# A change to a kernel

A Trainium2 kernel in raw Bass. Each change is traced through the code before it is run; then its result is given, and at the end why.

## The inputs

From the reference program:

~~~python
D_MODEL = 1024
BATCH = 1
SEQ = 256
DEPTH = 1
HEAD_DIM = 64
SCALE = HEAD_DIM ** -0.5
NEG_INF = -1e30
EPS = 1e-6
A_GROUPS = ((128, 1), (512, 4), (2048, 16))
A_HEADS_PER_GROUP = 4
A_HEADS = A_HEADS_PER_GROUP * len(A_GROUPS)
A_WIDTH = A_HEADS * HEAD_DIM
A_OUT = A_HEADS_PER_GROUP * HEAD_DIM
A_BLOCK = max(w // d for w, d in A_GROUPS)
LRU_WIDTH = D_MODEL // 2
LRU_BLOCKS = 8
LRU_BLOCK_DIM = LRU_WIDTH // LRU_BLOCKS
CONV_WIDTH = 4
LRU_C = 8.0
C_HEADS = 8
C_WIDTH = C_HEADS * HEAD_DIM
MOBA_BLOCK = 256
MOBA_TOPK = 3
MOBA_Q_CHUNK = 32
REL_BUCKETS = 32
REL_MAX_DIST = 2048
REL_HEADS = A_HEADS + C_HEADS
FFN_HIDDEN = -(-8 * D_MODEL // (3 * 256)) * 256
IN_SIZES = (A_WIDTH, A_WIDTH, A_WIDTH, LRU_WIDTH, LRU_WIDTH, C_WIDTH, C_WIDTH, C_WIDTH, 3 * D_MODEL)
IN_COLS = sum(IN_SIZES)
DEPTH_2 = 2
ROPE_THETA = 10000.0
Q_BLOCK = 128
A_HEADS_2 = 8
A_KV_HEADS = 2
A_WINDOW = 128
B_HEADS = 4
IDX_HEADS = 4
IDX_DIM = 64
IDX_TOPK_MAX = 256
C_HEADS_2 = 4
C_NOPE = 64
def setup_inputs(seed=0):
    out = dict(first_inputs(seed))
    for name, value in second_inputs(seed + 1).items():
        if name != "x":
            out[name + "_2"] = value
    return out
def setup_inputs(seed=0):
    import zlib
    import numpy as np
    out = dict(_drawn_inputs(seed))
    spreads = {}
    factors = {'lru_ba': 8.0,
     'lru_bx': 6.514,
     'attn_sinks_2': 5.63,
     'c_q_norm_g_2': 4.216,
     'c_kv_norm_g_2': 8.0}
    for name, (base, spread) in spreads.items():
        noise = np.random.default_rng([zlib.crc32(name.encode()), seed]).standard_normal(out[name].shape)
        drawn = base * np.exp(spread * noise) if base else spread * noise
        out[name] = jnp.asarray(drawn.astype(out[name].dtype))
    for name, factor in factors.items():
        out[name] = (out[name] * factor).astype(out[name].dtype)
    return out
~~~

## The kernel

This version passes the check below. Parts that the changes do not touch are left out, as marked.

~~~python
import math
from contextlib import ExitStack
import numpy as np
import concourse.bass as bass
from concourse import mybir
F32 = mybir.dt.float32
F32R = mybir.dt.float32r
ALU = mybir.AluOpType
ACT = mybir.ActivationFunctionType
AX = mybir.AxisListType
P = 128
S = 256
TT = S // P
D = 1024
KD = D // P
NEG = -1e30
SEL = -3e38
HD = 64
A_HEADS, A_GROUPS, A_PER = 12, 3, 4
C_HEADS = 8
# ... lines 21 to 27 left out
SCALE = HD ** -0.5
# ... lines 29 to 39 left out
TW = 2048
# ... lines 41 to 48 left out
T_PA, T_PB, T_PC, T_WO = 31, 32, 34, 36
T_FFN = 40
FFN_E = FFN // 256
T_L = T_FFN + 3 * FFN_E
# ... lines 53 to 85 left out
        order.extend((kind, e, part) for part in range(parts_of(kind, e)))
# ... lines 87 to 111 left out
def moe_tile(l, kind, e, part=0):
# ... lines 113 to 129 left out
        for i, (kind, e, part) in enumerate(RAW_ORDER):
            if kind in "PQ":
                add(i % RAW, 4 if kind == "P" else 2, pair_at, pair_tile(l, kind, e, part))
# ... lines 133 to 149 left out
L_SINGLES = [(7, 512, 0), (9, 768, 1)]
L_SIZES = {J_UQ: 768, J_UKV: 512, J_RT: 128, **{2 * q + half: 4 * L_PAIRS[q][1] for q in range(3) for half in range(2)}}
# ... lines 152 to 157 stand in the diff
    d = np.maximum(dist, 0)
    df = np.maximum(d, 1).astype(np.float32)
# ... lines 160 to 163 left out
C_FOUR, C_UP, C_SLOT = 1152, 1280, 1408
SLOTS = 3 * P
C_ALL = C_SLOT + SLOTS
# ... lines 167 to 173 left out
    for dim, cc, ss in ((64, C_CC, C_SS), (32, C_CC16, C_SS16)):
# ... lines 175 to 196 left out
def spread(ap, at, n):
    dims = [list(x) for x in ap.ap]
    dims.insert(at, [0, n])
    return bass.AP(ap.tensor, ap.offset, dims)
# ... lines 201 to 207 left out
    def __init__(self, eng, sem, base=0, per=0, turn=0):
        self.eng, self.sem, self.base, self.per, self.turn, self.n = eng, sem, base, per, turn, 0
    def __call__(self, ins, apart=None):
# ... lines 211 to 218 left out
def build(nc, I, out):
    with ExitStack() as ctx:
        def sb(name, shape, dt=F32):
            return ctx.enter_context(nc.sbuf_tensor(name, shape, dt))
        def sem(name):
            return ctx.enter_context(nc.semaphore(name))
        ps = ctx.enter_context(nc.psum_tensor("ps", [P, 8, 512], F32))
# ... lines 226 to 228 left out
        whi = sb("whi", [P, 3, TW], F32R)
        wlo = sb("wlo", [P, 3, TW], F32R)
        act_both = sb("act_both", [P, KD, 2, S], F32R)
        act_hi, act_lo = act_both[:, :, 0, :], act_both[:, :, 1, :]
        mix_hi = sb("mix_hi", [P, 10, S], F32R)
        mix_lo = sb("mix_lo", [P, 10, S], F32R)
        hid_hi, hid_lo = mix_hi[:, 8:10, :], mix_lo[:, 8:10, :]
        hid2_hi, hid2_lo = mix_hi[:, 0:2, :], mix_lo[:, 0:2, :]
        x_tok = sb("x_tok", [P, TT, D])
        cst = sb("cst", [P, C_ALL])
# ... lines 239 to 245 left out
        ident = cst[:, C_ID:C_ID + P]
        def carve(at, *shape):
            n = int(np.prod(shape))
            assert at + n <= arena_w
            v = arena[:, at:at + n]
            if len(shape) == 2:
                return v.rearrange("p (a b) -> p a b", a=shape[0])
            if len(shape) == 3:
                return v.rearrange("p (a b c) -> p a b c", a=shape[0], b=shape[1])
            return v
        R1, R2, R3 = 0, 30 * 256, 50 * 256
# ... lines 257 to 267 left out
        diag2 = carve(R2 + 2048, TT, P)
# ... lines 269 to 356 left out
        pair_silu_at, pair_prod_at = pbuf[:, 0, 512:768], pbuf[:, 1, 512:768]
        relu_t = [pbuf[:, :, :].rearrange("p a b -> p (a b)")[:, 0:1024], pbuf[:, :, :].rearrange("p a b -> p (a b)")[:, 1024:1536]]
# ... lines 359 to 364 stand in the diff
            sm_at[0] += n
            assert sm_at[0] <= 360
# ... lines 367 to 370 left out
        rstd = tiny(2)
# ... lines 372 to 392 left out
        g_col = sb("g_col", [P, 3 * KD])
# ... lines 394 to 397 left out
        bias_dram = nc.dram_tensor("bias_rows", (20, 2 * S), F32, kind="Internal")
        raw_in = [sem(f"raw_in{i}") for i in range(RAW)]
        hi_made, lo_made, tile_used = sem("hi_made"), sem("lo_made"), sem("tile_used")
        ring_free, cols_half, first_rows = sem("ring_free"), sem("cols_half"), sem("first_rows")
        p_read = sem("p_read")
        lay_in, c2_in = sem("lay_in"), sem("c2_in")
        tok_ready = sem("tok_ready")
        tr_full, tr_hi, tr_lo = sem("tr_full"), sem("tr_hi"), sem("tr_lo")
        var_ready, rstd_ready = sem("var_ready"), sem("rstd_ready")
# ... lines 407 to 409 left out
        gate_sum, up_sum = sem("gate_sum"), sem("up_sum")
        pair_silu, pair_prod, pair_turned, pair_hidden, pair_used = (sem("pair_silu"), sem("pair_prod"), sem("pair_turned"),
                                                                     sem("pair_hidden"), sem("pair_used"))
# ... lines 413 to 418 stand in the diff
        prm_full, prm_sb = sem("prm_full"), sem("prm_sb")
        sc_full, l_ready, p_ready, pt_full, pt_ready, pv_full, o_ready = (
# ... lines 421 to 446 left out
        early_out, row_out = sem("early_out"), sem("row_out")
# ... lines 448 to 450 left out
        def apart(eng, semaphore, value):
            if isinstance(value, int):
                eng.wait_ge(semaphore, value)
                return
            with eng.register() as awaited:
# ... lines 456 to 465 stand in the diff
                heads = [g * A_PER + i for g in range(A_GROUPS)]
                w = S if t else P
                return dict(t=t, w=w, n=3, low=[x % 2 for x in heads], joint=True, par=u % 2, slot=u % 4, probs=u % 2 * 768, one_bank=False, scale=SCALE,
# ... lines 469 to 616 left out
                    n = pair_tile(l, "P", x, i)
# ... lines 618 to 652 left out
        def _(pool):
# ... lines 654 to 703 left out
            for l in range(LAYERS):
# ... lines 705 to 751 left out
                pool.wait_ge(ring_free, l * 8 + (N_COL + 8))
# ... lines 753 to 758 left out
        def _(pe):
            link = Chain(pe, pe_seq)
            def tile_ready(c, v=0):
                pe.wait_ge(lo_made, v * 3 + (c + 1))
            def three(o, ah, al, bh, bl, first, last):
                pe.matmul(o, ah, bh, start=first, stop=False)
                pe.matmul(o, ah, bl, start=False, stop=False)
                return pe.matmul(o, al, bh, start=False, stop=last)
            def cols_tile(c, v, bank, n, rows, parts=(0, 1)):
                tile_ready(c, v)
                s = c % 3
                wh = whi[:, s, 0:KD * n].rearrange("p (k c) -> p k c", k=KD)
                wl = wlo[:, s, 0:KD * n].rearrange("p (k c) -> p k c", k=KD)
                for part in parts:
                    m = slice(part * P, (part + 1) * P)
                    for k in range(KD):
                        f, g = k == 0, k == KD - 1
                        if rows:
                            o = ps[:, bank, part * 256:part * 256 + n]
                            last = three(o, act_hi[:, k, m], act_lo[:, k, m], wh[:, k, :], wl[:, k, :], f, g)
                        else:
                            o = ps[:, bank, part * 256:(part + 1) * 256]
# ... lines 781 to 804 stand in the diff
                    for i in range(4):
                        k = 4 * half + i
                        cols = src[:, t, half * 512:half * 512 + 512].rearrange("p (d j) -> p j d", j=4)[:, i, :] if by_four else \
                            src[:, t, k * P:(k + 1) * P]
                        x = pe.transpose(ps[:, first_bank + 2 * t + half, i * P:(i + 1) * P], cols, ident)
                    x.then_inc(tr_full, 1)
            def scores(u, n, lk):
                pe.wait_ge(l_ready, n - 1 if u["one_bank"] else n) if not (isinstance(n, int) and n == 0) else None
# ... lines 813 to 828 left out
            def keep_warm(bank, n, rows=idle_rows):
                for _ in range(n):
                    pe.matmul(ps[:, bank, :].rearrange("p (a b) -> p a b", a=2), rows[:, 0, 0:P], rows, start=True, stop=True)
# ... lines 832 to 860 left out
            pe.transpose(ps[:, 2, 0:KD], g_rows, ident[0:KD, 0:KD]).then_inc(gmix_full, 1)
            keep_warm(3, 6)
            for t in range(TT):
                pe.wait_ge(diag_set, t + 1)
                for k in range(KD):
                    o = ps[:, 4 + k // 2, (k % 2) * S + t * P:(k % 2) * S + (t + 1) * P]
# ... lines 867 to 878 stand in the diff
                wl = wlo[:, c % 3, :].rearrange("p (k c) -> p k c", k=KD)
                for part in parts:
                    m = slice(part * P, (part + 1) * P)
                    for k in range(KD):
                        if k:
                            pe.matmul(ps[:, bank + part, 0:256], wl[:, k, m], act_hi[:, k, :], start=False, stop=False)
                        x = pe.matmul(ps[:, bank + part, :].rearrange("p (a b) -> p a b", a=2), wh[:, k, m], act_both[:, k, :, :],
# ... lines 886 to 893 stand in the diff
                o = ps[:, 0, 0:256]
# ... lines 895 to 913 stand in the diff
                wl = wlo[:, s % 3, :].rearrange("p (k c) -> p k c", k=4)
                m = slice(t * P, (t + 1) * P)
# ... lines 916 to 920 left out
                if t:
                    x.then_inc(tile_used, 1)
            for s in range(N_COL):
# ... lines 924 to 926 left out
                if 9 <= s < 17:
                    pe.wait_ge(ring_free, 9)
# ... lines 929 to 931 left out
                paired = isinstance(COL_TILES[s], tuple)
# ... lines 933 to 939 stand in the diff
                    if COL_TILES[s][1] == 0:
                        pe.wait_ge(ring_free, s)
# ... lines 942 to 973 left out
                if s == 28:
                    pe.wait_ge(o_ready, 14)
                    pe.wait_ge(pt_ready, 14)
                    for q in range(6):
                        src = o_a[:, :, q * P:(q + 1) * P] if q < 2 else o_c[:, :, (q - 2) * P:(q - 1) * P]
# ... lines 979 to 982 left out
            def project(c, bank, kk, k0, t):
                wh = whi[:, c % 3, :].rearrange("p (k c) -> p k c", k=kk)
                wl = wlo[:, c % 3, :].rearrange("p (k c) -> p k c", k=kk)
# ... lines 986 to 999 left out
            pe.wait_ge(ring_free, N_COL - 1)
# ... lines 1001 to 1003 left out
            pe.wait_ge(ring_free, N_COL)
            project(T_PA, 0, 2, 0, 0).then_inc(tile_used, 1)
            pe.wait_ge(hb_lo, 1)
            for j in range(2):
                tile_ready(T_PB + j)
                project(T_PB + j, 4 + 2 * j, 4, 2, 0)
                project(T_PB + j, 5 + 2 * j, 4, 2, 1).then_inc(tile_used, 1)
            pe.wait_ge(p_read, 1)
            for j in range(2):
# ... lines 1013 to 1016 left out
                project(T_PC + j, 2 * j + 1, 4, 6, 1).then_inc(tile_used, 1)
            pe.wait_ge(p_read, 3)
            for j in range(4):
# ... lines 1020 to 1045 stand in the diff
                with pe.Fori(2, count) as e:
                    gate_up(c0 - 1, v0 + e, e)
                    down(c0 + 1, v0 + e, e, False, False)
                down(c0 + 3 * count - 1, v0, count, False, True)
            experts(T_FFN, 0, FFN_E)
            for l in range(LAYERS):
                v = l * (L_TILES // 3)
                lk = link
                def half_columns(q, half, t, each=None, rounded=None, remainders=None):
                    w = L_PAIRS[q][1]
                    n = T_L + 3 * v + 2 * q + half
                    wh, wl = (x[:, n % 3, 0:4 * w].rearrange("p (k c) -> p k c", k=4) for x in (whi, wlo))
                    o, m = ps[:, t, 0:w], slice(t * P, (t + 1) * P)
                    if rounded is None:
                        for i in range(4):
                            k = 4 * half + i
                            if each is not None:
                                each(k)
                            x = three(o, act_hi[:, k, m], act_lo[:, k, m], wh[:, i, :], wl[:, i, :], k == 0, k == KD - 1)
                        return x
                    rounded()
                    for i in range(4):
                        k = 4 * half + i
                        pe.matmul(o, act_hi[:, k, m], wh[:, i, :], start=k == 0, stop=False)
                        pe.matmul(o, act_hi[:, k, m], wl[:, i, :], start=False, stop=False)
                    remainders()
                    for i in range(4):
                        k = 4 * half + i
# ... lines 1074 to 1089 stand in the diff
                    keep_warm(2, 4)
                    turn(x_tok, 0, l * 8 - 4, first_bank=2)
                    for half in range(2):
                        tile_ready(T_L + half, v)
                        for t in range(TT):
# ... lines 1095 to 1097 left out
                            x = half_columns(0, half, t, None, lambda: pe.wait_ge(tr_hi, l * 12 + 2 * t + half - 3),
# ... lines 1099 to 1101 left out
                        x.then_inc(tile_used, 1)
# ... lines 1103 to 1108 left out
                def pairs(c0, n):
# ... lines 1110 to 1112 left out
                def pair_columns(q, half, t):
                    if half == 0:
                        pe.wait_ge(ring_free, l * 8 + (N_COL + 2 * q - 1 + t))
# ... lines 1116 to 1119 left out
                    if t == 1:
                        x.then_inc(tile_used, 1)
                def columns(i):
                    j, c0, bank = L_SINGLES[i]
                    pe.wait_ge(ring_free, l * 8 + (N_COL + 5 + i))
                    cols_tile(T_L + j, v, bank, 256, True)
                def up_queries():
# ... lines 1127 to 1130 left out
                    wh = whi[:, s, 0:768].rearrange("p (k c) -> p k c", k=2)
# ... lines 1132 to 1342 left out
                    n = pair_tile(l, "P", x, i)
# ... lines 1344 to 1459 left out
        def _(act):
# ... lines 1461 to 1469 left out
            def turned_hi(n, dst, first_bank):
                for t in range(TT):
                    for half in range(2):
                        act.wait_ge(tr_full, n * 4 + (2 * t + half + 1))
                        act.activation(dst[:, 4 * half:4 * half + 4, t * P:(t + 1) * P],
                                       ps[:, first_bank + 2 * t + half, :].rearrange("p (k c) -> p k c", k=4), ACT.Copy).then_inc(tr_hi, 1)
# ... lines 1476 to 1489 left out
            def probs_out(u, n):
# ... lines 1491 to 1494 left out
                act.activation(pt[:, 0:m], banks(2, 4)[:, 0:m], ACT.Copy).then_inc(pt_ready, 1)
            act.dma_start(ident, I["shape_consts"][:, 0:P]).then_inc(c_in, 16)
# ... lines 1497 to 1503 left out
            for k in range(KD):
                act.wait_ge(k_full, k // 2 + 1)
                x = act.activation(act_hi[:, k, :], ps[:, 4 + k // 2, (k % 2) * S:(k % 2 + 1) * S], ACT.Copy, scale=g_col[:, k:k + 1])
                if k % 2:
                    x.then_inc(k_hi, 1)
            def sum_squares(nth):
                for t in range(TT):
                    for half in range(2):
# ... lines 1512 to 1523 stand in the diff
                if t:
                    act.wait_ge(tile_used, s + 1)
                else:
                    act.wait_ge(first_rows, HALVES_DONE.index(s) + 1)
                if ct == 6:
                    dst = va[:, t, 0:512]
                elif ct == 17:
                    dst = vc[:, t, :]
                else:
# ... lines 1533 to 1535 left out
                    dst = gates[:, t, c:c + 512]
                act.activation(dst, ps[:, (s - 1 + t) % 2, :], ACT.Sigmoid if ct == 19 + 2 * G_NOW else ACT.Copy).then_inc(ring_free, 1)
            def evac(s):
# ... lines 1539 to 1543 left out
                act.wait_ge(tile_used, s + 1)
                src = ps[:, s % 2, :].rearrange("p (a b) -> p a b", a=2)
                if ct < 3:
                    dst = qa[:, 2 * ct:2 * ct + 2, :]
                elif ct < 6:
                    dst = ka[:, 2 * (ct - 3):2 * (ct - 3) + 2, :]
                elif ct < 9:
                    dst = va[:, :, (ct - 6) * 256:(ct - 5) * 256]
                elif ct < 11:
                    if ct == 9:
                        act.wait_ge(pad_zero, 1)
                        act.wait_ge(k_lo, 4)
                    dst = xbp[:, 2 * (ct - 9):2 * (ct - 9) + 2, 3:3 + S]
                elif ct < 13:
                    dst = gb[:, 2 * (ct - 11):2 * (ct - 11) + 2, :]
                elif ct < 15:
                    dst = qc[:, 2 * (ct - 13):2 * (ct - 13) + 2, :]
                elif ct < 17:
                    dst = kc[:, 2 * (ct - 15):2 * (ct - 15) + 2, :]
                if ct < 3 or 13 <= ct < 15:
                    dst = dst.rearrange("p a (t q) -> p (a t) q", q=P)
                    src = backward(src.rearrange("p a (t q) -> p (a t) q", q=P))
                act.activation(dst, src, ACT.Copy).then_inc(ring_free, 1)
            for s in range(N_COL):
# ... lines 1568 to 1596 left out
                if s == 24:
                    act.wait_ge(gelu_in, 1)
                    act.activation(gelu_t, gelu_t, ACT.Tanh, scale=0.7978845608028654).then_inc(gelu_tanh, 1)
# ... lines 1600 to 1615 left out
                if s in (29, 30):
                    if s == 29:
                        act.wait_ge(ring_free, 29)
# ... lines 1619 to 1622 left out
            act.activation(mix_hi[:, 2:6, :], xc, ACT.Copy).then_inc(hb_hi, 1)
# ... lines 1624 to 1627 left out
            for j in range(2):
                act.wait_ge(merged_turned, j + 1)
                act.activation(act_hi[:, 4 * j:4 * j + 4, :], banks(2 * j, 2 * j + 2).rearrange("p (k s) -> p k s", s=S), ACT.Copy)\
                    .then_inc(m_hi, 1)
            split_hi(T_WO + 2)
# ... lines 1633 to 1644 stand in the diff
                def hidden(e, c, v, dst=hid_hi):
                    act.wait_ge(t_ready, e + 1)
# ... lines 1647 to 1655 stand in the diff
                silu(1, c0 + 2, v0)
                split_hi(c0 + 6, v0)
                def body(e, last):
# ... lines 1659 to 1668 left out
                hidden(count - 1, None, 0, hid2_hi)
            experts(T_FFN, 0, FFN_E)
            for l in range(LAYERS):
# ... lines 1672 to 1680 stand in the diff
                act.dma_start(sinks, rows_of(I["attn_sinks_2"][l])).then_inc(lay_in, 16)
# ... lines 1682 to 1684 left out
                def evac_pair(q, t):
                    if t == 0:
                        act.wait_ge(cols_half, l * 3 + q + 1)
                    else:
                        act.wait_ge(tile_used, l * L_TILES + (T_L + 2 * q + 2))
                    c0, w = L_PAIRS[q]
                    dst, src = h[:, t, c0:c0 + w], ps[:, t, 0:w]
# ... lines 1692 to 1701 stand in the diff
                    for i, (dst, b0, n) in enumerate(pieces):
                        src = banks(bank, bank + 2)[0:k, b0 * P:(b0 + n) * P].rearrange("p (a b) -> p a b", b=S)
                        x = act.activation(dst, src, ACT.Copy)
                    x.then_inc(tb_free, 1)
                def split(j):
                    split_hi(T_L + j, v, L_SIZES.get(j, TW))
# ... lines 1708 to 1713 stand in the diff
                    split(3)
# ... lines 1715 to 1725 left out
                act.wait_ge(ring_free, l * 8 + (N_COL + 3))
# ... lines 1727 to 1732 left out
                act.wait_ge(ring_free, l * 8 + (N_COL + 4))
# ... lines 1734 to 1750 left out
                act.wait_ge(tile_used, l * L_TILES + (T_L + J_UQ + 1))
# ... lines 1752 to 1810 left out
                def silu(p):
                    e = MOE_SEQ[p]
                    for q in range(2 if wide(e) else 1):
                        j = first_product(p) + q
                        if wide(e) and q == 0:
                            act.wait_ge(m_gu, l * 4 + e + 1)
                        else:
                            act.wait_ge(tile_used, moe_used(l, "B", e))
                        act.activation(silu_at[j % 2], ps[:, GU_BANKS[j % 2], 0:256], ACT.Silu).then_inc(m_silu, 1)
# ... lines 1820 to 1825 left out
                    act.wait_ge(pair_used, pair_tile(l, "P", x, 3) + 1)
# ... lines 1827 to 1870 left out
        def _(dve):
            link = Chain(dve, dve_seq)
            def split_lo(c, v=0, n=TW):
                dve.wait_ge(hi_made, v * 3 + (c + 1))
                dve.tensor_tensor(wlo[:, c % 3, 0:n], raw_of(c, v)[:, 0:n], whi[:, c % 3, 0:n].bitcast(F32), ALU.subtract)\
                    .then_inc(lo_made, 1)
# ... lines 1877 to 1896 left out
                lk(dve.scalar_tensor_tensor(out=p, in0=scores_at(u), scalar=u["scale"], in1=u["bias"], op0=ALU.mult, op1=ALU.add))
# ... lines 1898 to 1941 left out
            for s in range(N_COL):
# ... lines 1943 to 2001 left out
                if s == 29:
# ... lines 2003 to 2008 left out
                    for b in range(3):
                        a = (0, 6, 8)[b]
                        dve.wait_ge(ot_hi, b + 1)
                        dve.tensor_tensor(mix_lo[:, a:a + 2, :].rearrange("p a (t q) -> p (a t) q", q=P),
                                          backward(ps[:, (2, 3, 6)[b], :].rearrange("p (a q) -> p a q", q=P)),
                                          mix_hi[:, a:a + 2, :].bitcast(F32).rearrange("p a (t q) -> p (a t) q", q=P),
                                          ALU.subtract).then_inc(ot_lo, 1)
# ... lines 2016 to 2018 left out
            dve.tensor_tensor(mix_lo[:, 2:6, :], xc, mix_hi[:, 2:6, :].bitcast(F32), ALU.subtract).then_inc(hb_lo, 1)
            split_lo(T_PA + 2)
            tmp = carve(R3, TT, 512)
            dve.wait_ge(tile_used, T_PA + 1)
            dve.wait_ge(g_sig, 2)
            dve.wait_ge(ring_free, N_COL)
# ... lines 2025 to 2027 left out
            for i, (c, b0) in enumerate(((T_PB, 4), (T_PB + 1, 6), (T_PC, 0), (T_PC + 1, 2))):
                split_lo(T_PB + 2 + i)
                dve.wait_ge(tile_used, c + 1)
# ... lines 2031 to 2038 left out
                else:
                    ins.then_inc(m_ready, 1)
# ... lines 2041 to 2079 stand in the diff
                                             ps[:, bank:bank + 2, :].rearrange("p a (s b) -> p a b s", s=2), AX.X, ALU.add)
                def gate(e, c, v):
                    dve.wait_ge(tile_used, v * 3 + (c + 1))
# ... lines 2083 to 2088 stand in the diff
                        dve.wait_ge(t_ready, e)
                    sum_of(f_up, 2).then_inc(up_sum, 1)
                    if not (isinstance(e, int) and e == 0):
# ... lines 2092 to 2094 left out
                    dve.tensor_tensor(f_t, f_up, f_silu, ALU.mult).then_inc(t_ready, 1)
                def hidden(e, hi=hid_hi, lo=hid_lo):
# ... lines 2097 to 2108 stand in the diff
                def body(e, last):
# ... lines 2110 to 2115 stand in the diff
                        split_lo(c0 + 3, v0 + e)
                with dve.Fori(2, count - 1) as e:
                    body(e, False)
                body(count - 1, True)
# ... lines 2120 to 2130 stand in the diff
                def split(j):
                    split_lo(T_L + j, v, L_SIZES.get(j, TW))
                def idx_rope(t):
                    dve.wait_ge(ring_free, l * 8 + (N_COL + 1 + t))
# ... lines 2135 to 2143 left out
                dve.wait_ge(c2_in, 16)
# ... lines 2145 to 2153 left out
                dve.wait_ge(ring_free, l * 8 + (N_COL + 2))
# ... lines 2155 to 2166 left out
                def strike_out(r):
                    for o, w in ((0, S), (S, P)):
                        src = score if r == 0 else pick
# ... lines 2170 to 2432 left out
~~~

## The check

Each version is built for the chip and then run in the instruction-level simulator with its race detector on. The run must end, and the outputs must be finite and agree with the reference within bounds. A version can fail by a data race, a semaphore race, a deadlock, NaN or inf, wrong values, a read of memory that it has not written, or a refusal by the build. The simulator fills memory that was never written with NaN and refuses most reads of bytes that still belong to an earlier tile. The race detector takes semaphore waits and drains, with what follows from them, as order. Queue order serves between TensorE's matmuls and transposes, except in the row-tile case below; on another engine it does not order a compute instruction's write after an earlier compute instruction's read, whatever the distance. It also counts as data races, when nothing orders them, two engines on one PSUM bank and 32-partition quadrant, reads included; two matmuls from different row tiles of one tiling mode into one bank and quadrant; and two Pool instructions in which different Q7 cores both read or both write the same 16 partitions, the cores being counted from each operand's start partition. A wait on an engine's compute instruction covers its earlier compute instructions. Most reads of SBUF or PSUM bytes last written under another tensor's name are refused, padding included.

## Change 1, to the kernel above

~~~diff
--- before.py
+++ after.py
@@ -152,6 +152,7 @@
 U_L0, U_PER = 14, 12
 MIX_BANK = ((3, 4), (5, 3))
 OUT_BANK = (0, 6)
+EARLY_BANK = ((2, 2, 3, 3, 4, 4, 5, 5), (6, 6, 6, 6, 7, 7, 5, 5))
 WARM = {0: 2, 1: 3, 9: 1, 10: 1, 11: 1, 12: 2}
 def rel_bucket(dist):
     max_exact = REL_BUCKETS // 2
@@ -359,6 +360,7 @@
         f_silu = carve(R1, 512)
         f_t = carve(R1 + 512, 512)
         f_gate, f_up = carve(R1 + 1024, 512), carve(R1 + 1536, 512)
+        rstd_rows = carve(R1 + 2048, S)
         sm_at = [0]
         def tiny(n):
             v = small[:, sm_at[0]:sm_at[0] + n]
@@ -413,6 +415,8 @@
         gmix_in, gmix_full, gmix_col, sq_sum, warm_rows, diag_set = (sem("gmix_in"), sem("gmix_full"), sem("gmix_col"), sem("sq_sum"),
                                                                      sem("warm_rows"), sem("diag_set"))
         k_full, k_hi, k_lo, x_added, gcol2 = sem("k_full"), sem("k_hi"), sem("k_lo"), sem("x_added"), sem("gcol2")
+        early_full, early_hi, early_lo = sem("early_full"), sem("early_hi"), sem("early_lo")
+        rows_full, rows_set, gate_ready = sem("rows_full"), sem("rows_set"), sem("gate_ready")
         bd_zero, pad_zero = sem("bd_zero"), sem("pad_zero")
         mhalf_set = sem("mhalf_set")
         ext_full, ext_sb, ext_out, bias_in = sem("ext_full"), sem("ext_sb"), sem("ext_out"), sem("bias_in")
@@ -456,10 +460,12 @@
                 eng.reg_mov(awaited, value)
                 eng.wait_ge(c_in, 16)
                 eng.wait_ge(semaphore, awaited)
-        def turned_at(k, m, apart):
-            if apart and m.start:
-                return ps[:, 6 + k // 4, (k % 4) * P:(k % 4 + 1) * P]
-            return ps[:, 2 + k // 2, (k % 2) * S + m.start:(k % 2) * S + m.stop]
+        def early_at(t, k):
+            bank = EARLY_BANK[t][k]
+            c = EARLY_BANK[t][:k].count(bank) * P
+            return ps[:, bank, c:c + P]
+        def early_shared(t, k):
+            return max(x for x in range(KD) if EARLY_BANK[t][x] == EARLY_BANK[t][k])
         def unit_first(u):
             if u < 8:
                 i, t = u // 2, 1 - u % 2
@@ -781,24 +787,39 @@
                             last = three(o, wh[:, k, m], wl[:, k, m], act_hi[:, k, :], act_lo[:, k, :], f, g)
                 if parts[-1] == 1:
                     last.then_inc(tile_used, 1)
-            def down_tile(c, v, hi, lo, first, last):
+            def down_tile(c, v, hi, lo, first, last=0):
                 tile_ready(c, v)
                 s = c % 3
                 wh = whi[:, s, :].rearrange("p (k c) -> p k c", k=2)
                 wl = wlo[:, s, :].rearrange("p (k c) -> p k c", k=2)
-                for t in range(TT):
-                    for half in range(2):
-                        for k in range(2):
-                            m, n = slice(t * P, (t + 1) * P), slice(half * 512, half * 512 + 512)
-                            o = ps[:, 4 + 2 * t + half, :]
-                            f, g = first and k == 0, last and k == 1
-                            a, b, cc, d = hi[:, k, m], lo[:, k, m], wh[:, k, n], wl[:, k, n]
-                            pe.matmul(o, a, cc, start=f, stop=False)
-                            pe.matmul(o, a, d, start=False, stop=False)
-                            x = pe.matmul(o, b, cc, start=False, stop=g)
-                        if last and not (t and half):
-                            x.then_inc(early_out, 1)
-                x.then_inc(tile_used, 1)
+                def rows(t, half, ks=(0, 1)):
+                    m, n = slice(t * P, (t + 1) * P), slice(half * 512, half * 512 + 512)
+                    for k in ks:
+                        x = three(ps[:, 4 + 2 * t + half, :], hi[:, k, m], lo[:, k, m], wh[:, k, n], wl[:, k, n],
+                                  first and k == 0, last > 0 and k == 1)
+                    return x
+                if not last:
+                    for t in range(TT):
+                        for half in range(2):
+                            x = rows(t, half)
+                    x.then_inc(tile_used, 1)
+                    return
+                rows(0, 0).then_inc(early_out, 1)
+                rows(0, 1).then_inc(early_out, 1)
+                turn_early(last, 0, 0)
+                rows(1, 0).then_inc(early_out, 1)
+                turn_early(last, 0, 1)
+                if last == 1:
+                    rows(1, 1, (0,))
+                    turn_early(last, 1, 0)
+                    rows(1, 1, (1,)).then_inc(tile_used, 1)
+                else:
+                    rows(1, 1).then_inc(tile_used, 1)
+            def turn_early(nth, t, half):
+                pe.wait_ge(x_added, 4 * nth - 4 + 2 * t + half + 1)
+                for k in range(4 * half, 4 * half + 4):
+                    x = pe.transpose(early_at(t, k), x_tok[:, t, k * P:(k + 1) * P], ident)
+                x.then_inc(early_full, 1)
             def turn(src, t, before, by_four=False, first_bank=0, halves=(0, 1)):
                 for half in halves:
                     pe.wait_ge(tok_ready, before + 2 * t + half + 1)
@@ -867,12 +888,6 @@
                     x = pe.matmul(o, x_tok[:, t, k * P:(k + 1) * P], diag[:, t, :], start=True, stop=True)
                     if t == TT - 1 and k % 2:
                         x.then_inc(k_full, 1)
-            def turn_scaled(t, apart, signal):
-                for k in range(KD):
-                    o = turned_at(k, slice(t * P, (t + 1) * P), apart)
-                    x = pe.matmul(o, x_tok[:, t, k * P:(k + 1) * P], diag2[:, t, :], start=True, stop=True)
-                    if signal and k % (4 if apart and t else 2) == (3 if apart and t else 1):
-                        x.then_inc(k_full, 1)
             def both_tile(c, v, bank, parts=(0, 1)):
                 tile_ready(c, v)
                 wh = whi[:, c % 3, :].rearrange("p (k c) -> p k c", k=KD)
@@ -886,8 +901,9 @@
                                       start=k == 0, stop=k == KD - 1)
                         if not k:
                             pe.matmul(ps[:, bank + part, 0:256], wl[:, k, m], act_hi[:, k, :], start=False, stop=False)
-                x.then_inc(tile_used, 1)
-            def first_tile(c, pairs, apart):
+                if parts[-1] == 1:
+                    x.then_inc(tile_used, 1)
+            def first_tile(c):
                 wh = whi[:, c % 3, :].rearrange("p (k c) -> p k c", k=KD)
                 wl = wlo[:, c % 3, :].rearrange("p (k c) -> p k c", k=KD)
                 m = slice(0, P)
@@ -895,19 +911,45 @@
                 pe.wait_ge(hi_made, c + 1)
                 for k in range(KD):
                     if k % 2 == 0:
-                        pe.wait_ge(k_hi, pairs + k // 2 + 1)
+                        pe.wait_ge(k_hi, k // 2 + 1)
                     pe.matmul(o, wh[:, k, m], act_hi[:, k, :], start=k == 0, stop=False)
                 pe.wait_ge(lo_made, c + 1)
                 for k in range(KD):
-                    pe.matmul(o, wl[:, k, m], act_hi[:, k, :], start=False, stop=apart and k == KD - 1)
+                    pe.matmul(o, wl[:, k, m], act_hi[:, k, :], start=False, stop=False)
                 for k in range(KD):
                     if k % 2 == 0:
-                        pe.wait_ge(k_lo, pairs + k // 2 + 1)
-                    pe.matmul(ps[:, 0, 256:512] if apart else o, wh[:, k, m], act_lo[:, k, :], start=apart and k == 0, stop=k == KD - 1)
-                if apart:
-                    both_tile(c, 0, 0, (1,))
-                else:
-                    cols_tile(c, 0, 0, 256, False, (1,))
+                        pe.wait_ge(k_lo, k // 2 + 1)
+                    pe.matmul(o, wh[:, k, m], act_lo[:, k, :], start=False, stop=k == KD - 1)
+                cols_tile(c, 0, 0, 256, False, (1,))
+            def first_gate(c):
+                wh = whi[:, c % 3, :].rearrange("p (k c) -> p k c", k=KD)
+                wl = wlo[:, c % 3, :].rearrange("p (k c) -> p k c", k=KD)
+                pe.wait_ge(lo_made, c + 1)
+                def rounded(part):
+                    m = slice(part * P, (part + 1) * P)
+                    for k in range(4):
+                        if part == 0:
+                            pe.wait_ge(early_hi, KD + k + 1)
+                        pe.matmul(ps[:, part, 0:256], wh[:, k, m], act_hi[:, k, :], start=k == 0, stop=False)
+                        pe.matmul(ps[:, part, 0:256], wl[:, k, m], act_hi[:, k, :], start=False, stop=False)
+                rounded(0)
+                turn_early(1, 1, 1)
+                rounded(1)
+                for part in range(2):
+                    m = slice(part * P, (part + 1) * P)
+                    for k in range(4):
+                        if part == 0:
+                            pe.wait_ge(early_lo, KD + k + 1)
+                        pe.matmul(ps[:, part, 256:512], wh[:, k, m], act_lo[:, k, :], start=False, stop=False)
+                for part in range(2):
+                    m = slice(part * P, (part + 1) * P)
+                    for k in range(4, KD):
+                        if part == 0:
+                            pe.wait_ge(early_lo, KD + k + 1)
+                        pe.matmul(ps[:, part, 0:256], wl[:, k, m], act_hi[:, k, :], start=False, stop=False)
+                        x = pe.matmul(ps[:, part, :].rearrange("p (a b) -> p a b", a=2), wh[:, k, m], act_both[:, k, :, :],
+                                      start=False, stop=k == KD - 1)
+                x.then_inc(tile_used, 1)
             def rows_half(s, t):
                 half = COL_TILES[s][1]
                 wh = whi[:, s % 3, :].rearrange("p (k c) -> p k c", k=4)
@@ -933,7 +975,7 @@
                 if s >= 2 and not (paired and COL_TILES[s][1]):
                     pe.wait_ge(ring_free, s - 1)
                 if s == 0:
-                    first_tile(0, 0, False)
+                    first_tile(0)
                 elif paired:
                     tile_ready(s)
                     rows_half(s, 0)
@@ -1020,26 +1062,26 @@
                 if j == 1:
                     turn_merged(1)
                 pe.wait_ge(m_lo, j // 2 + 1)
-                down_tile(T_WO + j, 0, act_hi[:, 2 * j:2 * j + 2, :], act_lo[:, 2 * j:2 * j + 2, :], j == 0, j == 3)
-            for t in range(TT):
-                if t == 0:
-                    keep_warm(0, 6, mix_hi[:, 0:2, :])
-                pe.wait_ge(diag_set, TT + t + 1)
-                turn_scaled(t, False, t == 1)
+                down_tile(T_WO + j, 0, act_hi[:, 2 * j:2 * j + 2, :], act_lo[:, 2 * j:2 * j + 2, :], j == 0, 1 if j == 3 else 0)
             def experts(c0, v0, count):
                 def gate_up(c, v, e):
-                    first = isinstance(e, int) and e == 0
-                    if first:
-                        first_tile(c, 4, True)
+                    if isinstance(e, int) and e == 0:
+                        first_gate(c)
+                        both_tile(c + 1, v, 2, (0,))
+                        pe.wait_ge(c2_in, 16)
+                        for t in range(TT):
+                            pe.wait_ge(diag_set, TT + t + 1)
+                            x = pe.matmul(ps[:, 4, t * P:(t + 1) * P], cst[:, C_FOUR:C_FOUR + P], diag2[:, t, :], start=True, stop=True)
+                        x.then_inc(rows_full, 1)
+                        both_tile(c + 1, v, 2, (1,))
                     else:
                         pe.wait_ge(gate_sum, e)
                         both_tile(c, v, 0)
-                    if not first:
                         pe.wait_ge(up_sum, e)
-                    both_tile(c + 1, v, 2)
+                        both_tile(c + 1, v, 2)
                 def down(c, v, e, first, last):
                     pe.wait_ge(hid_l, e)
-                    down_tile(c, v, hid2_hi if last else hid_hi, hid2_lo if last else hid_lo, first, last)
+                    down_tile(c, v, hid2_hi if last else hid_hi, hid2_lo if last else hid_lo, first, 2 if last else 0)
                 gate_up(c0, v0, 0)
                 gate_up(c0 - 1, v0 + 1, 1)
                 down(c0 + 1, v0 + 1, 1, True, False)
@@ -1074,16 +1116,15 @@
                         x = pe.matmul(o, act_lo[:, k, m], wh[:, i, :], start=False, stop=k == KD - 1)
                     return x
                 if l == 0:
-                    keep_warm(0, 6)
-                    for t in range(TT):
-                        pe.wait_ge(diag_set, 2 * TT + t + 1)
-                        turn_scaled(t, True, True)
                     for t in range(TT):
                         for half in range(2):
                             tile_ready(T_L + half)
-                            x = half_columns(0, half, t, lambda k: pe.wait_ge(k_lo, 8 + 4 * t + k // 2 + 1))
+                            x = half_columns(0, half, t, lambda k: pe.wait_ge(early_lo, 2 * KD + KD * t + k + 1))
                             if t:
                                 x.then_inc(tile_used, 1)
+                            elif half == 0:
+                                turn_early(2, 1, 0)
+                                turn_early(2, 1, 1)
                         if t == 0:
                             x.then_inc(cols_half, 1)
                 else:
@@ -1512,12 +1553,12 @@
                         act.wait_ge(x_added, 4 * nth - 4 + 2 * t + half + 1)
                         act.activation(squared[2 * t + half], x_tok[:, t, half * 512:half * 512 + 512], ACT.Square,
                                        accum_out=squares[:, 2 * t + half:2 * t + half + 1]).then_inc(sq_sum, 1)
-            def scaled_hi(g0, pairs, m, apart=False):
-                for k in range(KD):
-                    act.wait_ge(k_full, pairs + k // (4 if apart and m.start else 2) + 1)
-                    x = act.activation(act_hi[:, k, m], turned_at(k, m, apart), ACT.Copy, scale=g_col[:, g0 + k:g0 + k + 1])
-                    if k % 2:
-                        x.then_inc(k_hi, 1)
+            def early_rounded(nth, t):
+                for half in range(2):
+                    act.wait_ge(early_full, 4 * nth - 4 + 2 * t + half + 1)
+                    for k in range(4 * half, 4 * half + 4):
+                        act.activation(act_hi[:, k, t * P:(t + 1) * P], early_at(t, k), ACT.Copy,
+                                       scale=g_col[:, nth * KD + k:nth * KD + k + 1]).then_inc(early_hi, 1)
             split_hi(1)
             def evac_rows(s, t):
                 ct = COL_TILES[s][0]
@@ -1633,12 +1674,13 @@
             split_hi(T_WO + 3)
             split_hi(T_FFN)
             split_hi(T_FFN + 1)
+            act.wait_ge(gcol2, 1)
+            early_rounded(1, 0)
+            early_rounded(1, 1)
             sum_squares(1)
-            act.wait_ge(gcol2, 1)
-            scaled_hi(KD, 4, slice(0, S))
             def experts(c0, v0, count):
                 def silu(e, c, v):
-                    act.wait_ge(gate_sum, e + 1)
+                    act.wait_ge(gate_ready, e + 1)
                     if not (isinstance(e, int) and e == 0):
                         act.wait_ge(t_ready, e)
                     act.activation(f_silu, f_gate, ACT.Silu).then_inc(silu_done, 1)
@@ -1647,9 +1689,9 @@
                     if c is not None:
                         act.wait_ge(tile_used, v * 3 + (c + 1))
                     act.activation(dst, f_t.rearrange("p (a b) -> p a b", a=2), ACT.Copy).then_inc(hid_h, 1)
-                silu(0, c0, v0)
                 split_hi(c0 + 2, v0)
                 split_hi(c0 + 3, v0)
+                silu(0, c0, v0)
                 hidden(0, None, 0)
                 split_hi(c0 + 4, v0)
                 split_hi(c0 + 5, v0)
@@ -1672,9 +1714,9 @@
                 v = l * (L_TILES // 3)
                 if l == 0:
                     split_hi(T_L + 1)
+                    early_rounded(2, 0)
                     sum_squares(2)
-                    for t in range(TT):
-                        scaled_hi(2 * KD, 8 + 4 * t, slice(t * P, (t + 1) * P), True)
+                    early_rounded(2, 1)
                 else:
                     turned_hi(l * 3 - 1, act_hi, 2)
                     act.wait_ge(tok_ready, l * 8)
@@ -1692,10 +1734,15 @@
                     if c0 < AK:
                         dst = dst.rearrange("p (j b d) -> p b j d", b=2, d=HD)
                         src = src.rearrange("p (b j d) -> p b j d", b=2, d=HD)
-                    act.activation(dst, src, ACT.Copy).then_inc(ring_free, 1)
+                    act.activation(dst, src, ACT.Copy, scale=rstd[:, t:t + 1] if l == 0 else 1.0).then_inc(ring_free, 1)
                 def evac_single(i):
                     j, c0, bank = L_SINGLES[i]
                     act.wait_ge(tile_used, l * L_TILES + (T_L + j + 1))
+                    if l == 0:
+                        for t in range(TT):
+                            x = act.activation(h[:, t, c0:c0 + 256], ps[:, bank, t * 256:t * 256 + 256], ACT.Copy, scale=rstd[:, t:t + 1])
+                        x.then_inc(ring_free, 1)
+                        return
                     act.activation(h[:, :, c0:c0 + 256], ps[:, bank, :].rearrange("p (a b) -> p a b", a=2), ACT.Copy).then_inc(ring_free, 1)
                 def block_out(b, pieces, bank=2, k=P):
                     act.wait_ge(tb_full, l * 10 + (b + 1))
@@ -1708,6 +1755,7 @@
                 one = lambda x: x.rearrange("p (a b) -> p a b", a=1)
                 split(2)
                 if l == 0:
+                    act.wait_ge(rstd_ready, 6)
                     evac_pair(0, 0)
                     split(3)
                 else:
@@ -2041,39 +2089,45 @@
                     dve.wait_ge(m_hi, half + 1)
                     dve.tensor_tensor(act_lo[:, 4 * half:4 * half + 4, :], banks(2 * half, 2 * half + 2).rearrange("p (k s) -> p k s", s=S),
                                       act_hi[:, 4 * half:4 * half + 4, :].bitcast(F32), ALU.subtract).then_inc(m_lo, 1)
-            for n in range(T_WO + 2, T_FFN + 2):
+            for n in range(T_WO + 2, T_FFN + 1):
                 split_lo(n)
-            def add_and_factor(used, nth):
+            def early_sums(used, nth, rest):
                 def add(t, half):
                     dve.wait_ge(*((tile_used, used) if t and half else (early_out, 3 * nth - 2 + 2 * t + half)))
                     x = x_tok[:, t, half_of(half)]
-                    dve.tensor_tensor(x, x, ps[:, 4 + 2 * t + half, :], ALU.add).then_inc(x_added, 1)
+                    o = ps[:, 4 + 2 * t + half, :]
+                    if nth == 1:
+                        dve.tensor_tensor(x, x, o, ALU.add).then_inc(x_added, 1)
+                    else:
+                        dve.scalar_tensor_tensor(out=x, in0=o, scalar=rstd[:, t:t + 1], in1=x, op0=ALU.mult, op1=ALU.add).then_inc(x_added, 1)
+                def remainders(t, half):
+                    for k in range(4 * half, 4 * half + 4):
+                        dve.wait_ge(early_hi, 2 * KD * (nth - 1) + KD * t + early_shared(t, k) + 1)
+                        m = slice(t * P, (t + 1) * P)
+                        dve.scalar_tensor_tensor(out=act_lo[:, k, m], in0=early_at(t, k), scalar=g_col[:, nth * KD + k:nth * KD + k + 1],
+                                                 in1=act_hi[:, k, m].bitcast(F32), op0=ALU.mult, op1=ALU.subtract).then_inc(early_lo, 1)
                 def mean_square(t):
                     dve.wait_ge(sq_sum, 4 * nth - 2 + 2 * t + 2)
                     link(dve.tensor_tensor(var[:, t:t + 1], squares[:, 2 * t:2 * t + 1], squares[:, 2 * t + 1:2 * t + 2], ALU.add))
                     dve.tensor_scalar(var[:, t:t + 1], var[:, t:t + 1], 1.0 / D, EPS_RMS, ALU.mult, ALU.add).then_inc(var_ready, 1)
-                def diagonal(t):
-                    dve.wait_ge(rstd_ready, 2 * nth + t + 1)
-                    dve.tensor_scalar(diag2[:, t, :], ident, rstd[:, t:t + 1], None, ALU.mult).then_inc(diag_set, 1)
                 add(0, 0)
                 add(0, 1)
+                remainders(0, 0)
                 add(1, 0)
-                mean_square(0)
+                remainders(0, 1)
                 add(1, 1)
-                diagonal(0)
-                mean_square(1)
-                return diagonal
-            def scaled_lo(g0, pairs, m, apart=False):
-                for k in range(KD):
-                    dve.wait_ge(k_hi, pairs + (k // 4 * 2 + 2 if apart and m.start else k // 2 + 1))
-                    x = dve.scalar_tensor_tensor(out=act_lo[:, k, m], in0=turned_at(k, m, apart),
-                                                 scalar=g_col[:, g0 + k:g0 + k + 1], in1=act_hi[:, k, m].bitcast(F32),
-                                                 op0=ALU.mult, op1=ALU.subtract)
-                    if k % 2:
-                        x.then_inc(k_lo, 1)
+                if nth == 2:
+                    rest()
+                    for t in range(TT):
+                        mean_square(t)
+                for half in range(2):
+                    remainders(1, half)
+                if nth == 1:
+                    rest()
+                    for t in range(TT):
+                        mean_square(t)
             dve.wait_ge(gcol2, 1)
-            add_and_factor(T_FFN, 1)(1)
-            scaled_lo(KD, 4, slice(0, S))
+            early_sums(T_FFN, 1, lambda: split_lo(T_FFN + 1))
             def experts(c0, v0, count):
                 def sum_of(dst, bank):
                     return dve.tensor_reduce(dst.rearrange("p (a b) -> p a b", a=2),
@@ -2083,6 +2137,10 @@
                     if not (isinstance(e, int) and e == 0):
                         dve.wait_ge(silu_done, e)
                     sum_of(f_gate, 0).then_inc(gate_sum, 1)
+                def normed(e):
+                    dve.wait_ge(gate_sum, e + 1)
+                    g = f_gate.rearrange("p (a b) -> p a b", a=2)
+                    dve.tensor_tensor(g, g, spread(rstd_rows, 1, 2), ALU.mult).then_inc(gate_ready, 1)
                 def product(e, c, v):
                     dve.wait_ge(tile_used, v * 3 + (c + 1))
                     if not (isinstance(e, int) and e == 0):
@@ -2097,12 +2155,20 @@
                     dve.wait_ge(hid_h, e + 1)
                     dve.tensor_tensor(lo, f_t.rearrange("p (a b) -> p a b", a=2), hi.bitcast(F32), ALU.subtract).then_inc(hid_l, 1)
                 gate(0, c0, v0)
+                for t in range(TT):
+                    dve.wait_ge(rstd_ready, TT + t + 1)
+                    dve.tensor_scalar(diag2[:, t, :], ident, rstd[:, t:t + 1], 0.25, ALU.mult, ALU.mult).then_inc(diag_set, 1)
                 split_lo(c0 + 2, v0)
+                dve.wait_ge(rows_full, 1)
+                dve.tensor_copy(rstd_rows, ps[:, 4, 0:S]).then_inc(rows_set, 1)
+                dve.wait_ge(rows_set, 1)
+                normed(0)
                 product(0, c0 + 1, v0)
                 split_lo(c0 + 3, v0)
                 hidden(0)
                 split_lo(c0 + 4, v0)
                 gate(1, c0 + 2, v0)
+                normed(1)
                 split_lo(c0 + 5, v0)
                 product(1, c0 + 3, v0)
                 split_lo(c0 + 6, v0)
@@ -2110,6 +2176,7 @@
                     hidden(e - 1)
                     split_lo(c0 + 1, v0 + e)
                     gate(e, c0 - 1, v0 + e)
+                    normed(e)
                     split_lo(c0 + 2, v0 + e)
                     product(e, c0, v0 + e)
                     if not last:
@@ -2120,11 +2187,7 @@
                 split_lo(T_L)
                 hidden(count - 1, hid2_hi, hid2_lo)
             experts(T_FFN, 0, FFN_E)
-            split_lo(T_L + 1)
-            diagonal = add_and_factor(T_L, 2)
-            diagonal(1)
-            scaled_lo(2 * KD, 8, slice(0, P), True)
-            scaled_lo(2 * KD, 12, slice(P, S), True)
+            early_sums(T_L, 2, lambda: split_lo(T_L + 1))
             def layer(l, last):
                 v = l * (L_TILES // 3)
                 lk = link
~~~

### Trace

1. Hunks in order:
   - `EARLY_BANK` is a new bank table.
   - `rstd_rows` is carved at R1+2048, width 256.
   - Semaphores `early_*`, `rows_*` and `gate_ready` are new.
   - `early_at`/`early_shared` replace `turned_at`.
   - `down_tile` gains interleaved `turn_early`. `turn_scaled` goes.
   - `both_tile` raises `tile_used` only after part 1. `first_tile` is simplified and `first_gate` is added (banks 0, 1).
   - The PE diagonal turns go. A rows matmul goes into bank 4.
   - The layer's first columns wait on `early_lo`.
   - ACT: `early_rounded`; silu waits `gate_ready`; two splits move ahead of silu; evacuations scale by `rstd`; a `rstd_ready` 6 wait is added.
   - DVE: `early_sums`, `normed`, the 0.25 diagonal and the rows copy; `split_lo(T_FFN+1)` and `split_lo(T_L+1)` move.

2. Space and table. R1 is 7680, so `rstd_rows` covers 9728 to 9984, below R2 at 12800 and past f_up's end at 9728. Token block 0 uses banks 2,2,3,3,4,4,5,5. Block 1 uses 6,6,6,6,7,7,5,5. Block 1's k=6,7 count from zero in their own row, so they land on bank 5 columns 0 to 256, exactly where block 0's k=6,7 sat. That reuse is the first question.

3. Bank 5 reuse, nth=1. `turn_early(1,1,1)` waits `x_added` 4, raised by add(1,1). DVE order is add(0,0), add(0,1), remainders(0,0), add(1,0), remainders(0,1), add(1,1). The remainders of block 0 therefore precede the increment, and a wait covers earlier instructions. Those remainders waited `early_hi` 8 for k=6,7, so ACT has read bank 5 too. The same chain serves nth=2 with `x_added` 8. Closed.

4. The other banks against the down sums. `turn_early(1,0,0)` writes banks 2 and 3; PE had waited `m_lo` 2, so the merged reads are over. `turn_early(.,0,1)` writes banks 4 and 5 after `x_added` 2, or 6 for nth=2, when both were read by the adds. `turn_early(1,1,0)` writes bank 6 after `x_added` 3, add(1,0)'s read of bank 6. `rows(1,1)` meanwhile fills bank 7, read only after `tile_used` 40. For nth=2, banks 2 and 3 were last read by `sum_of(f_up, 2)`, before `hid_l` and before `x_added` 5. Nothing overlaps.

5. ACT against DVE on one bank. The Trainium skill's PSUM page makes even read against read on one bank and quadrant a collision. `early_shared` gives the last k in the bank: block 0 waits 2,2,4,4,6,6,8,8; block 1 waits 12 four times, then 14,14,16,16. DVE reads a bank only after ACT's last read of it, and ACT's next read of that bank needs a new transpose. Closed.

6. act_hi/act_lo overwritten under T_WO+3? Its operands are k=6,7. ACT's half 0 of block 0 touches k=0..3 after `early_full` 1, behind T_WO and T_WO+1 on PE. Half 1 writes k=4..7, columns 0:128, after `early_full` 2, behind rows(0,*); the remaining rows(1,*) read columns 128:256. Block 1's half 1 waits `early_full` 4, issued after all rows. act_lo follows `early_hi`, so it inherits these orders. Disjoint or ordered.

7. Counting for nth=1 cycles. PE's `rounded(0)` needs `early_hi` 9 to 12: ACT's block 1 half 0, fed by `early_full` 3. PE then turns the last half; ACT reaches 16, DVE reaches `early_lo` 16. `rest()` splits T_FFN+1, which `both_tile(c + 1)` needs; first_gate needs only T_FFN, split before. sum_squares(1) follows early_rounded(1,1), then mean_square awaits `sq_sum` 4 and 6. gate(0) needs `tile_used` 41, raised by first_gate. The diagonals await `rstd_ready` 3 and 4 and raise `diag_set` to 4. PE waits 3 and 4, then raises `rows_full`. The ACT splits ahead of silu need `tile_used` 40 and 41. No cycle in the printed lines.

8. first_gate's sums. k=0 starts on columns 0:256 of banks 0 and 1. The skill's PSUM page says the clear covers the whole 2 KiB bank, so the first `wh*lo` into 256:512 with `start=False` overwrites. For k below 4 the three products are wh·hi, wl·hi, wh·lo; for k from 4 the act_both matmul gives wh·hi and wh·lo, plus wl·hi. All terms appear once, and the two column halves are reduced by `sum_of`. Right.

9. rstd rows. The diagonal is rstd·0.25; the matmul by C_FOUR gives a row broadcast if that constant is four everywhere, consistent with its name and the 0.25. Its contents and the issue of the `c2_in` DMA are left out. PE waits 16 on it, the same value DVE waits in the layer. Bank 4 was last read by block 0's remainders, before the split that PE awaited; the copy precedes `hid_l` 1, which PE awaits before `down` writes bank 4.

10. Normalisation algebra. Gate is multiplied by `rstd_rows` per token before silu. Up stays unscaled, and the nth=2 add multiplies the down result by `rstd[:, t:t+1]`. Product is linear in up, so this is exact. Are those still the nth=1 values? The nth=2 `var` writes follow all four adds on DVE, and their signal gates the next rstd. `normed` waits `gate_sum` e+1, its own write, and `rows_set` before reading; gate's next overwrite waits `silu_done`, which follows `gate_ready`.

11. nth=2. Early outs are 4, 5, 6; `tile_used` T_L serves the last. ACT does early_rounded(2,0), sum_squares(2), early_rounded(2,1). DVE does its adds, `split_lo(T_L+1)`, mean squares, then block 1's remainders. PE's half 0 of t=0 waits `early_lo` 17 to 20, then turns block 1 on `x_added` 7 and 8, then half 1 needs T_L+1. `split_hi(T_L+1)` is issued on ACT before all this. Block 1 waits 25 to 32. ACT waits `rstd_ready` 6 after split(2), whose slot predecessor T_L-1 is the last down. No stall.

12. Layer scaling. evac_pair and evac_single both multiply by `rstd` for l=0, per token block, and keep one `ring_free` increment each. ACT takes a [P,1] scale. A later rewrite of `rstd` inside the layer lies in left-out lines.

13. Removed waits. `k_hi`, `k_lo` and `k_full` beyond 4 and `diag_set` beyond 4 lose both producers and printed waiters. `gcol2` is still awaited by ACT and DVE.

14. Weighing. The riskiest new access is the second use of bank 5, closed by remainders(0,1) standing before add(1,1), whose `x_added` PE awaits. Residual doubt is C_FOUR, the `c2_in` load and the late rstd writer, all unseen. The forecast is that the version passes.

Verdict before the run: it passes the check (chance of passing: 77 in 100).

### Result

The version passed the check. It also gave the right result on a Trainium2 chip.

## Why change 1 passed

A near version failed with a data race:

~~~text
PsumBankConflict: PSUM bank conflict (core 0): DVE READ(ps) and the earlier Activation READ(ps) both use PSUM bank 2, partitions 0-31, and nothing orders them: the earlier instruction is Activation instruction #149 and engine DVE is only synchronized with Activation instructions through #146.
Prior Instruction I-7192 : ACT Activation out=[dt.float32r@act_both_set+1536:[[4096, 128], [1, 128]]] in=[dt.float32@ps_set+1408:[[4096, 128], [1, 128]], 0, dt.float32@g_col_set+11:[[24, 128], [1, 1]], 0] func=ActivationFunctionType.Copy  update:S[early_hi]++1
[cut]
~~~

From that version to this one:

~~~diff
--- before.py
+++ after.py
@@ -153,4 +153,5 @@
 MIX_BANK = ((3, 4), (5, 3))
 OUT_BANK = (0, 6)
+EARLY_BANK = ((2, 2, 3, 3, 4, 4, 5, 5), (6, 6, 6, 6, 7, 7, 5, 5))
 WARM = {0: 2, 1: 3, 9: 1, 10: 1, 11: 1, 12: 2}
 def rel_bucket(dist):
@@ -461,5 +462,9 @@
                 eng.wait_ge(semaphore, awaited)
         def early_at(t, k):
-            return ps[:, 2 + 4 * t + k // 4, (k % 4) * P:(k % 4 + 1) * P]
+            bank = EARLY_BANK[t][k]
+            c = EARLY_BANK[t][:k].count(bank) * P
+            return ps[:, bank, c:c + P]
+        def early_shared(t, k):
+            return max(x for x in range(KD) if EARLY_BANK[t][x] == EARLY_BANK[t][k])
         def unit_first(u):
             if u < 8:
@@ -936,5 +941,5 @@
                         if part == 0:
                             pe.wait_ge(early_lo, KD + k + 1)
-                        pe.matmul(ps[:, part, 256:512], wh[:, k, m], act_lo[:, k, :], start=k == 0, stop=False)
+                        pe.matmul(ps[:, part, 256:512], wh[:, k, m], act_lo[:, k, :], start=False, stop=False)
                 for part in range(2):
                     m = slice(part * P, (part + 1) * P)
@@ -2098,5 +2103,5 @@
                 def remainders(t, half):
                     for k in range(4 * half, 4 * half + 4):
-                        dve.wait_ge(early_hi, 2 * KD * (nth - 1) + KD * t + k + 1)
+                        dve.wait_ge(early_hi, 2 * KD * (nth - 1) + KD * t + early_shared(t, k) + 1)
                         m = slice(t * P, (t + 1) * P)
                         dve.scalar_tensor_tensor(out=act_lo[:, k, m], in0=early_at(t, k), scalar=g_col[:, nth * KD + k:nth * KD + k + 1],
~~~

The place where this could most easily break is PSUM shared by ScalarE and VectorE: `early_rounded` and `remainders` both read the transposes through `early_at`. The message states the rule: two engines on one bank and 32-partition quadrant need an order, reads included. The PSUM page agrees and reports the same collision on trn2.

The near version waited `early_hi` for `+ k + 1`. Its block 0 kept k=0 to 3 in bank 2. The named ACT read, `ps_set+1408` with `g_col_set+11`, is bank 2 column 384, so nth=1 and k=3. DVE was ordered only through #146, three instructions earlier: k=0, which matches a wait on `early_hi` 1. The paired DVE read is thus likely the k=0 remainder.

Here `early_shared(t, k)` sets each wait to the block's last ACT read in the bank, for nth=1: 2,2,4,4,6,6,8,8 for block 0 and 12,12,12,12,14,14,16,16 for block 1. `EARLY_BANK` puts two 128-column transposes of block 0 in a bank, so its waits go at most one count beyond `k + 1`.

The table reuses bank 5 for block 1, k=6 and 7. That holds because `remainders(0, 1)` stands before `add(1, 1)`, whose `x_added` 4 PE awaits in `turn_early(1, 1, 1)`. For nth=2 the value is 8.

The trace in hindsight. The forecast was right. Step 5 decided it: its waits recount to 2,2,4,4,6,6,8,8 and 12 four times, 14,14,16,16, the exact order that the near version lacked. Step 3 closed the bank 5 reuse. Step 2 has its addresses wrong: `R1, R2, R3 = 0, 30 * 256, 50 * 256` makes R1 0 and R2 7680, so `rstd_rows` covers 2048 to 2304 and `f_up` ends at 2048; its conclusion, that the rows start where `f_up` ends and stay below R2, still holds. Steps 9 and 12 rested on left-out lines: the contents of `C_FOUR`, the issue of the `c2_in` load and a later writer of `rstd`. The claim in step 7 that the ACT splits need `tile_used` 40 and 41 also leans on the unprinted body of `split_hi`. The correct values in simulator and on chip settle that these do no harm in this run.

To carry over. When two engines read slices of the same PSUM bank and 32-partition quadrant, check that the second engine waits for the first engine's last read there (or that the first engine's later reads wait for the second), not just for its read of the matching slice; when a bank is then reused, find the wait that puts both readers before the next write.
